# A change to a kernel

A Trainium2 kernel in raw Bass. Each change is traced through the code before it is run; then its result is given, and at the end why.

## The inputs

From the reference program:

~~~python
D_MODEL = 2048
BATCH = 1
SEQ = 256
DEPTH = 2
HEAD_DIM = 128
D_MIX = D_MODEL
N_HEADS_A = 10
N_HEADS_B = 6
N_HEADS_C = 8
N_HEADS_D = 8
IDX_HEADS = 16
IDX_DIM = 64
TOPK_MAX = 256
DILATED = ((128, 1), (512, 4), (2048, 16))
BLOCK = 128
ROPE_THETA = 10000.0
EPS = 1e-6
A_Q = N_HEADS_A * HEAD_DIM
IDX_Q = IDX_HEADS * IDX_DIM
B_W = N_HEADS_B * HEAD_DIM
C_W = N_HEADS_C * HEAD_DIM
D_W = N_HEADS_D * HEAD_DIM
SPLIT0 = (A_Q, HEAD_DIM, HEAD_DIM, IDX_Q, IDX_DIM, IDX_HEADS, B_W, B_W, B_W, D_MIX)
SPLIT1 = (C_W, C_W, C_W, D_W, D_W, D_W, N_HEADS_D, D_MIX)
IN0 = sum(SPLIT0)
IN1 = sum(SPLIT1)
F32 = jnp.float32
DEPTH_2 = 1
MIX_WIDTH = D_MODEL
NSA_HEADS = 8
NSA_KV_HEADS = 2
HEAD_DIM_2 = MIX_WIDTH // 2 // NSA_HEADS
NSA_WIDTH = NSA_HEADS * HEAD_DIM_2
GQA_GROUP = NSA_HEADS // NSA_KV_HEADS
KV_WIDTH = NSA_KV_HEADS * HEAD_DIM_2
ROPE_DIM = HEAD_DIM_2 // 4
ROPE_THETA_2 = 500000.0
CMP_LEN = 32
CMP_STRIDE = 16
CMP_HIDDEN = 2 * HEAD_DIM_2
SEL_LEN = 64
N_GATES = 3
def setup_inputs(seed=0):
    out = dict(first_inputs(seed))
    for name, value in second_inputs(seed + 1).items():
        if name != "x":
            out[name + "_2"] = value
    return out
def setup_inputs(seed=0):
    import zlib
    import numpy as np
    out = dict(_drawn_inputs(seed))
    spreads = {}
    factors = {'norm0': 3.512,
     'norm1': 4.839,
     'ff1_pre_g_2': 4.094,
     'ff1_post_g_2': 5.879,
     'mix_pre_g_2': 3.349,
     'mix_post_g_2': 13.265,
     'cmp_pos_k_2': 6.599,
     'nsa_gate_b_2': 46.309,
     'rg_b_a_2': 54.633,
     'rg_b_i_2': 40.988,
     'attn_out_g_2': 26.37,
     'rec_out_g_2': 26.669,
     'ff2_pre_g_2': 22.841,
     'ff2_post_g_2': 36.728,
     'ple_pre_g_2': 34.367,
     'ple_post_g_2': 25.248,
     'cmp_pos_v_2': 5.906,
     'conv_b_2': 4.946}
    for name, (base, spread) in spreads.items():
        noise = np.random.default_rng([zlib.crc32(name.encode()), seed]).standard_normal(out[name].shape)
        drawn = base * np.exp(spread * noise) if base else spread * noise
        out[name] = __import__('jax').numpy.asarray(drawn.astype(out[name].dtype))
    for name, factor in factors.items():
        out[name] = (out[name] * factor).astype(out[name].dtype)
    return out
~~~

## The kernel

This version passes the check below. Parts that the changes do not touch are left out, as marked.

~~~python
from contextlib import ExitStack
import numpy as np
import concourse.bass as bass
from concourse import mybir
F32 = mybir.dt.float32
F32R = mybir.dt.float32r
I32 = mybir.dt.int32
ACT = mybir.ActivationFunctionType
ALU = mybir.AluOpType
AX_X = mybir.AxisListType.X
P = 128
SEQ = 256
NT = SEQ // P
D = 2048
KC = D // P
BW = 512
UC = 4
UNIT = UC * BW
RAW = 4
PARTS = 2
DFF = 5632
FB = DFF // BW
# ... lines 23 to 25 left out
EPS = 1e-6
# ... lines 27 to 35 left out
ZQ, ZKC, ZVC, ZKS, ZVS, ZKW, ZVW, ZG, ZX, ZY = 0, 1024, 1280, 1536, 1792, 2048, 2304, 2560, 2584, 3608
# ... lines 37 to 45 left out
        both = np.stack([np.cos(ang), np.sin(ang)], 1).astype(np.float32)
# ... lines 47 to 65 left out
def build(nc, t):
    blocks, units_of, block_of = [], {}, {}
    def plan(w, c0, widths, chunks=KC):
        first = len(blocks)
        for width in widths:
            in_turn([(w, c0, width, [(k, min(UC, chunks - k)) for k in range(0, chunks, UC)])])
            c0 += width
        return first
    def plan_other(units):
        return in_turn([(None, 0, 0, [None] * units)])
    def in_turn(several, turns=None):
        first = len(blocks)
        blocks.extend((None,) + b for b in several)
        if turns is None:
            turns = [n for n, b in enumerate(several) for _ in b[3]]
        for n in turns:
            b = first + n
            units_of.setdefault(b, []).append(len(block_of))
            block_of[len(block_of)] = (b, len(units_of[b]) - 1)
        for b in range(first, len(blocks)):
            blocks[b] = (units_of[b][0],) + blocks[b][1:]
        return first
    def out_blocks(w):
        k = [(c, UC) for c in range(0, KC, UC)]
        first = in_turn([(w, 0, BW, k), (w, BW, BW, k)], [0, 1] * 4)
# ... lines 91 to 100 left out
    FF1 = plan_other(12 * FB)
    def quarter(chunks):
        return [(k, UC) for k in chunks]
# ... lines 104 to 110 left out
    MIX_Y = plan(t["w_in_2"], ZY + BW, [BW])
    MIX_Q = plan(t["w_in_2"], ZQ, [BW])
    MIX_WINDOW = plan(t["w_in_2"], ZKW, [BW])
    MIX_SELECTED = plan(t["w_in_2"], ZKS, [BW])
# ... lines 115 to 125 stand in the diff
    pair_of, drains_before, drains = {}, {}, [0, 0]
    for b in range(len(blocks)):
        if b not in (FF1, FF2):
            pair_of[b] = sum(drains) % 2
            drains_before[b] = drains[pair_of[b]]
# ... lines 131 to 138 stand in the diff
    with ExitStack() as ctx:
        def sb(name, shape, dt=F32):
            return ctx.enter_context(nc.sbuf_tensor(name, shape, dt))
# ... lines 142 to 144 left out
        with nc.sbuf_tensor("w_lo", [P, RAW, UNIT], F32R) as w_lo:
# ... lines 146 to 148 left out
        x_hi = sb("x_hi", [P, KC, SEQ], F32R)
        x_lo = sb("x_lo", [P, KC, SEQ], F32R)
# ... lines 151 to 162 left out
        with nc.sbuf_tensor("work", [P, 4096], F32) as work:
            pass
        with nc.sbuf_tensor("value_parts", [P, 2, 1024], F32R) as value_parts:
            pass
        scaled = sb("scaled", [P, 2, BW])
# ... lines 168 to 174 stand in the diff
        z2 = z[:, 0:2 * W2].rearrange("p (t n) -> p t n", t=NT)
        rot_a, rot_b = z[:, 13984:14752], z[:, 14752:15520]
        ik_twice = z[:, 15520:15776].rearrange("p (t n) -> p t n", t=NT)
        grow = z[:, 12288:14336]
        out2 = z[:, 2048:6144].rearrange("p (t n) -> p t n", t=NT)
# ... lines 180 to 186 stand in the diff
        probT = work[:, 2560:2944]
        rest_a = work[:, 2944:3456]
        rest_b = work[:, 3456:3840]
        GAIN = {"n0": 0, "n1": 16, "ff1": 32, "mix": 48, "attn": 64, "rec": 72, "ff2": 80, "ple": 96}
# ... lines 191 to 197 left out
        last_weighted = [z[:, o:o + 2 * BW].rearrange("p (t n) -> p t n", t=NT) for o in (0, 1024, 10752, 14336)]
# ... lines 199 to 219 left out
        out_gain = z[:, W2 + ZX:W2 + ZX + D]
# ... lines 221 to 245 left out
        parts_used = sem("parts_used")
        drained = [sem("even_drained"), sem("odd_drained")]
        st_scaled, st_turned, st_gained, st_hi, st_done = (
            sem(n) for n in ("chunks_scaled", "chunks_turned", "chunks_gained", "chunks_hi", "chunks_done"))
        root_ready, rstd_ready = sem("root_ready"), sem("rstd_ready")
        act_chain, dve_chain = sem("act_chain"), sem("dve_chain")
# ... lines 252 to 265 left out
        first_tile_done, tail_added, tail_squared, tail_based, tail_rooted = (
            sem(n) for n in ("first_tile_done", "tail_added", "tail_squared", "tail_based", "tail_rooted"))
        ff_tanh, ff_silu, hid_ready, added = (sem(n) for n in ("ff_tanh", "ff_silu", "hid_ready", "added"))
        strict_landed, p_landed, mix_landed = sem("strict_landed"), sem("p_landed"), sem("mix_landed")
# ... lines 270 to 273 left out
        made = {n: sem(n) for n in (
            "rec_x_turned", "rec_y_turned", "rec_padded", "rec_y_gelu", "rec_conv", "rec_r_product", "rec_r_tanh",
            "rec_log_a", "rec_a", "rec_i_product", "rec_i_tanh", "rec_square", "rec_root", "rec_out_squared",
            "rec_summed", "rec_norm_root", "rec_ready", "rec_hi", "rec_lo", "lam_exp",
# ... lines 278 to 284 stand in the diff
            if b < L0_GATE or (L1_QKV <= b < L1_GATE and b != L1_FORGET) or (MIX_COMPRESSED <= b < OUT_PART and b not in CMP):
# ... lines 286 to 292 stand in the diff
                drain_kind[b] = "gate"
            elif b < L1_QKV or L1_OUT <= b < FF1:
# ... lines 295 to 304 stand in the diff
                return z0[:, :, c0:c0 + width]
            if L1_QKV <= b < L1_OUT:
# ... lines 307 to 313 stand in the diff
            return res[:, :, c0:c0 + width]
        def added_before(no):
            return no * 4 * FB + 1
        def summed(b):
            return ps[:, 2 * pair_of[b]:2 * pair_of[b] + 2, 0:blocks[b][3]]
# ... lines 319 to 387 left out
        def _(sp):
# ... lines 389 to 411 left out
            def load_units(u0, u1):
                for u in range(u0, u1):
                    b, place = block_of[u]
                    _, w, c0, width, units = blocks[b]
                    j = u % RAW
                    if b in CMP:
                        w1 = t[("cmp_k_w1", "cmp_v_w1")[CMP.index(b)]]
                        load(u, j, raw[:, j, :].rearrange("p (l n) -> p l n", l=8),
                             w1[place * 1024:(place + 1) * 1024, :].rearrange("(l p) n -> p l n", p=P))
                    else:
                        k0, n = units[place]
                        load(u, j, slot(j, n, width),
                             w[k0 * P:(k0 + n) * P, c0:c0 + width].rearrange("(k p) n -> p k n", p=P))
# ... lines 425 to 467 left out
            def ff1_gain():
                sp.wait_ge(res_gained, 4)
# ... lines 470 to 472 left out
            sp.wait_ge(parts_used, end_unit[CMP[0]])
            for m, name in enumerate(("rg_w_a", "rg_w_i")):
                sp.dma_start(rg[:, m], t[name].rearrange("b i j -> i b j")).then_inc(mix_landed, 16)
            for m, name in enumerate(("cmp_k_w2", "cmp_v_w2")):
                sp.dma_start(cmp_w2[:, m], t[name].rearrange("(k p) n -> p k n", p=P)).then_inc(mix_landed, 16)
# ... lines 478 to 495 stand in the diff
                sp.wait_ge(res_updated, 24 + 4 + g + 1)
                c = slice(g * BW, (g + 1) * BW)
                sp.dma_start(t["out"][:, 1, c], res[:, 1, c]).then_inc(out_landed, 16)
            sp.wait_ge(out_landed, 80)
# ... lines 500 to 503 left out
        def _(pool):
            nc.gpsimd.memset(ones[:], 1.0).then_inc(made["const_made"], 1)
# ... lines 506 to 521 left out
        def _(pe):
            at = [0]
            def unit(u, j, k0, n, width, bank, first, last, x=(x_hi, x_lo), half=None):
# ... lines 525 to 527 left out
                for c in range(n) if half is None else range(half * n // 2, (half + 1) * n // 2):
# ... lines 529 to 532 left out
                    for tt in range(NT):
                        o = ps[:, bank + tt, 0:width]
                        s = slice(tt * P, (tt + 1) * P)
                        nc.tensor.matmul(o, x[0][:, k0 + c, s], hi[:, c, 0:width], start=first and c == 0, stop=False)
                        nc.tensor.matmul(o, x[0][:, k0 + c, s], lo[:, c, 0:width], start=False, stop=False)
                        m = nc.tensor.matmul(o, x[1][:, k0 + c, s], hi[:, c, 0:width], start=False,
# ... lines 539 to 545 stand in the diff
                for tt in range(NT):
                    if before:
                        before(tt)
# ... lines 549 to 554 stand in the diff
                                             stop=last and c == n - 1)
                    if signal and tt == 0:
                        m.then_inc(first_tile_done, 1)
                m.then_inc(parts_used, 1)
            def advance(n, x=(x_hi, x_lo)):
                for _ in range(n):
                    u = at[0]
                    b, place = block_of[u]
                    _, _, _, width, units = blocks[b]
                    if place == 0 and drains_before[b]:
                        pe.wait_ge(drained[pair_of[b]], drains_before[b])
                    unit(u, u % RAW, *units[place], width, 2 * pair_of[b], place == 0, place == len(units) - 1, x)
                    at[0] += 1
            def advance_half(half):
                u = at[0]
                b, place = block_of[u]
                _, _, _, width, units = blocks[b]
                if half == 0 and place == 0 and drains_before[b]:
# ... lines 573 to 586 stand in the diff
                def body(n, i, r):
                    pair = pair_of[b + r]
                    pe.wait_ge(drained[pair], i + drains_before[b + r])
                    for j, (k0, m) in enumerate(units):
# ... lines 591 to 605 left out
            def staged(name, g, groups=4):
                pe.wait_ge(st_done, turned_before[name] + 2 * min(g + 1, groups))
            def first_block(name, src, ready, next_unit, groups=4):
                turn_group(name, 0, src, ready)
                for g in range(4):
                    if g + 1 < groups:
# ... lines 612 to 618 stand in the diff
                        pe.wait_ge(st_done, turned_before[name] + s - 3)
                    for c in range(UC):
                        m = nc.tensor.transpose(ps[:, turn_bank(s), c * P:(c + 1) * P], src(s % 2, s // 2 * UC + c),
# ... lines 622 to 635 stand in the diff
                    if g:
                        turn_group(name, g - 1, src, ready)
                for g in range(4):
                    staged(name, g)
                    next_unit(g)
                    if g == 0:
                        turn_group(name, 3, src, ready)
            def of_res(tt, c):
# ... lines 644 to 651 stand in the diff
                    pe.wait_ge(qk_copied, n)
                for m, c0 in enumerate((q,) if keys_kept(n) else (q, k)):
# ... lines 654 to 657 left out
            def logits(n):
                kind = jobs[n][4]
# ... lines 660 to 686 left out
            def mix(n):
                zz, _, _, vv, _ = jobs[n]
# ... lines 689 to 697 left out
            def turn_y(layer, g):
                zz, c0 = ((z0, G0), (z1, G1))[layer]
# ... lines 700 to 827 left out
            def residual_ready(s):
                b = L0_OUT + s // 2
                pe.wait_ge(drained[pair_of[b]], drains_before[b] + 1)
# ... lines 831 to 835 left out
            pe.wait_ge(const_landed, ALL_CONST)
            pe.wait_ge(made["const_made"], 1)
# ... lines 838 to 849 stand in the diff
            def feed_forward(b, no, hname):
                u0 = first_unit[b]
                h0 = no * FB
# ... lines 853 to 899 left out
            def updated(no):
                return lambda s: pe.wait_ge(res_updated, 8 * no + s + 1)
            tiled_first_block("mix", of_res, updated(0), next_by_tile)
# ... lines 903 to 991 left out
            def turn_attention(s):
# ... lines 993 to 996 left out
                i.then_inc(st_turned, 1)
            for s in range(4):
                turn_attention(s)
                if s == 1:
# ... lines 1001 to 1018 stand in the diff
            chain = [0]
            norms = [0]
            tails, sums = [0], [0]
            both_loaded = [False]
            def link(ins):
                chain[0] += 1
                ins.then_inc(act_chain, 1)
                act.wait_ge(act_chain, chain[0])
# ... lines 1027 to 1037 left out
            def split_next(u):
                if u < N_UNITS:
                    split_hi(u, u % RAW)
            def drain(b):
                kind = drain_kind[b]
                if kind == "residual":
                    act.wait_ge(drained[pair_of[b]], drains_before[b] + 1)
                    if b >= L1_OUT:
# ... lines 1046 to 1055 stand in the diff
                    for tt in range(NT):
                        i = nc.scalar.activation(place_of(b)[:, tt], summed(b)[:, tt], ACT.Copy,
                                                 scale=rstd[:, tt:tt + 1])
                    i.then_inc(drained[pair_of[b]], 1)
                elif kind == "part":
                    for tt in range(NT):
                        i = nc.scalar.activation(out_part[:, tt], summed(b)[:, tt], ACT.Copy)
                    i.then_inc(drained[pair_of[b]], 1)
                elif kind == "output" and b == MIX_OUT + 2:
                    act.wait_ge(made["part_added"], 1)
# ... lines 1066 to 1077 left out
                    i.then_inc(gate_tanh, 1)
                elif kind == "tanh":
# ... lines 1080 to 1085 stand in the diff
                                         ACT.Gelu_apprx_tanh).then_inc(drained[pair_of[b]], 1)
            def squares(rows, sums, j, done=None):
# ... lines 1088 to 1092 left out
                else:
                    i.then_inc(done, 1)
                    act.wait_ge(done, j + 1)
# ... lines 1096 to 1099 left out
            def tail_sums(rows, j, factor=1.0):
                for tt in range(NT):
                    i = nc.scalar.activation(scaled[:, tt, 0:BW], rows[tt], ACT.Square, scale=factor * D ** -0.5,
                                             accum_out=post_ssq[:, tt, j:j + 1])
                i.then_inc(tail_squared, 1)
                sums[0] += 1
                act.wait_ge(tail_squared, sums[0])
            def tail_root_of(tt, row, factor=1.0):
                link(nc.scalar.activation(scaled[:, tt, 0:BW], row, ACT.Square, scale=factor * D ** -0.5,
                                          accum_out=post_ssq[:, tt, 3:4]))
                if tt == 0:
                    tails[0] += 1
                    act.wait_ge(tail_based, tails[0])
                nc.scalar.activation(tail_root[:, tt:tt + 1], post_ssq[:, tt, 3:4], ACT.Sqrt,
                                     bias=tail_base[:, tt:tt + 1]).then_inc(tail_rooted, 1)
            def res_block(j):
                return [res[:, tt, j * BW:(j + 1) * BW] for tt in range(NT)]
            def advance(n, held=False):
                for _ in range(n):
                    u = at[0]
                    if not held:
                        split_next(u + PARTS)
                    b, place = block_of[u]
                    if place == len(blocks[b][4]) - 1:
                        drain(b)
                    at[0] += 1
            def until(u):
                advance(u - at[0])
# ... lines 1128 to 1145 left out
            def res_norm(ready=None):
                def norm(g):
# ... lines 1148 to 1150 left out
                    if g == 3:
                        mean_of(next_ssq, 1.0 / D, EPS, root)
                        nc.scalar.activation(root, root, ACT.Sqrt).then_inc(root_ready, 1)
# ... lines 1154 to 1159 stand in the diff
                    if gain:
                        act.wait_ge(st_gained, gained_before[name] + s + 1)
                        nc.scalar.activation(dst, gained[:, s % 2], ACT.Copy).then_inc(st_hi, 1)
                    else:
                        act.wait_ge(st_turned, turned_before[name] + s + 1)
                        nc.scalar.activation(dst, ps[:, 6 + s % 2, :].rearrange("p (k n) -> p k n", k=UC),
                                             ACT.Copy).then_inc(st_hi, 1)
            def first_block(name, gain=True, norm=None, held=False):
# ... lines 1168 to 1174 left out
                for g in range(4):
                    if g < 3:
                        hi_group(name, g + 1, gain)
                    if name == "n0" and g == 0:
                        split_hi(1, 1)
# ... lines 1180 to 1187 stand in the diff
                        hi_group(name, g + 1)
                    advance(1)
            def last_and_first_block(name, norm, between=None):
# ... lines 1191 to 1204 left out
            def copy_qk(n):
                kind = jobs[n][4]
# ... lines 1207 to 1349 left out
            def feed_forward(b, no, hname):
# ... lines 1351 to 1382 left out
                splits(u + 10, 2, 3)
                hidden_hi(FB - 1, x_hi, 2)
# ... lines 1385 to 1396 stand in the diff
            tiled_first_block("mix", updated_norm(0))
            advance(2)
# ... lines 1399 to 1401 left out
            for m in range(2):
                act.wait_ge(made["cmp_summed"], m + 1)
                nc.scalar.activation(cmp_parts[m][0], cmp_x[m], ACT.Copy).then_inc(made["cmp_hi"], 1)
# ... lines 1405 to 1488 left out
            scale_attention(3)
            attention_hi(1)
# ... lines 1491 to 1518 stand in the diff
            chain = [0]
            norms = [0]
            tails = [0]
            V = nc.vector
            def link(ins):
                chain[0] += 1
                ins.then_inc(dve_chain, 1)
                dve.wait_ge(dve_chain, chain[0])
# ... lines 1527 to 1541 left out
            def drain(b):
                kind = drain_kind[b]
                done = lambda: dve.wait_ge(parts_used, end_unit[b])
# ... lines 1545 to 1548 left out
                elif kind == "output":
# ... lines 1550 to 1552 left out
                    if j == 2:
                        V.tensor_tensor(out_part, summed(b), out_part, ALU.add).then_inc(made["part_added"], 1)
                    dve.wait_ge(tail_squared, 3 + j + 1)
                    V.tensor_tensor(place_of(b), out_part if j == 2 else summed(b), gain_row(j, out_gain),
                                    ALU.mult).then_inc(drained[pair_of[b]], 1)
                elif kind == "gate":
                    skip = 8 if b == L1_FORGET else 0
# ... lines 1560 to 1575 stand in the diff
                if u < N_UNITS:
                    split_lo(u, u % RAW)
            def advance(n, held=False):
                for _ in range(n):
                    u = at[0]
                    if not held:
                        split_next(u + PARTS)
                    b, place = block_of[u]
                    if place == len(blocks[b][4]) - 1:
                        drain(b)
                    at[0] += 1
            def until(u):
                advance(u - at[0])
# ... lines 1589 to 1592 left out
            def tail_sum(eps):
                tails[0] += 1
                dve.wait_ge(tail_squared, 3 * tails[0])
                link(V.tensor_reduce(tail_base, post_ssq[:, :, 0:3], AX_X, ALU.add))
                V.tensor_scalar(tail_base, tail_base, eps, None, ALU.add).then_inc(tail_based, 1)
# ... lines 1598 to 1600 left out
            def reciprocal_root(dst=None):
# ... lines 1602 to 1643 left out
            def gain_tile(name, g, tt):
                s = 2 * g + tt
                dve.wait_ge(st_turned, turned_before[name] + s + 1)
                column = cols[:, GAIN[name] + g * UC:GAIN[name] + (g + 1) * UC]
                V.tensor_tensor(gained[:, tt], ps[:, turn_bank(s), :].rearrange("p (k n) -> p k n", k=UC),
                                column.unsqueeze(2).to_broadcast([P, UC, P]), ALU.mult).then_inc(st_gained, 1)
            def lo_tile(name, g, tt):
# ... lines 1651 to 1666 stand in the diff
                third()
                for g in range(4):
# ... lines 1669 to 1694 left out
            def add_output(src):
                def update(g, tt):
# ... lines 1697 to 1993 left out
            def feed_forward(b, no, hname):
# ... lines 1995 to 2012 left out
                def down_added(u, i, j):
                    dve.wait_ge(parts_used, u + (j + 1))
                    bank = 4 + 2 * (j % 2)
# ... lines 2016 to 2040 left out
                for j in range(4):
                    split_next(u + 10 + j)
                    down_added(u + 8, FB - 2, j)
                    if j == 2:
                        hidden_lo(FB - 1, x_hi, x_lo, 2)
                u = at[0] - 4
                dve.wait_ge(grow_landed, 32 * (no + 1))
# ... lines 2048 to 2059 stand in the diff
                        dve.wait_ge(parts_used, at[0])
# ... lines 2061 to 2079 stand in the diff
                i = V.tensor_scalar(ang[:, tt, :], cols[:, INV:INV + 16], pos_f[:, tt:tt + 1], None, ALU.mult)
            link(i)
            link(V.tensor_scalar(cyc, ang, float(np.float32(0.5 / np.pi)), ROUND, ALU.mult, ALU.add))
# ... lines 2083 to 2101 left out
            for m, pos in enumerate((POSK, POSV)):
                dve.wait_ge(made["cmp_turned"], m + 1)
                x = cmp_x[m].rearrange("p (l g c) -> p l g c", l=32, g=2)
                for g in range(2):
                    for half in range(2):
                        src = ps[:, 4 + m, g * SEQ:(g + 1) * SEQ].rearrange("p (c l) -> p l c", l=16)
# ... lines 2108 to 2202 left out
            def attention_gain(s):
                tt, g = s % 2, s // 2
                dve.wait_ge(st_turned, turned_before["attn"] + s + 1)
                column = cols[:, GAIN["attn"] + g * UC:GAIN["attn"] + (g + 1) * UC]
                V.tensor_tensor(gained[:, tt], ps[:, attn_bank(s), :].rearrange("p (k n) -> p k n", k=UC),
                                column.unsqueeze(2).to_broadcast([P, UC, P]), ALU.mult).then_inc(st_gained, 1)
            for g in range(2):
                for tt in range(NT):
                    attention_gain(2 * g + tt)
# ... lines 2212 to 2241 stand in the diff
                    dve.wait_ge(first_tile_done, 4)
                else:
                    dve.wait_ge(parts_used, first_unit[b] + 1)
# ... lines 2245 to 2296 left out
~~~

## The check

Each version is built for the chip and then run in the instruction-level simulator with its race detector on. The run must end, and the outputs must be finite and agree with the reference within bounds. A version can fail by a data race, a semaphore race, a deadlock, NaN or inf, wrong values, a read of memory that it has not written, or a refusal by the build. The simulator fills memory that was never written with NaN and refuses most reads of bytes that still belong to an earlier tile. The race detector takes semaphore waits and drains, with what follows from them, as order. Queue order serves between TensorE's matmuls and transposes, except in the row-tile case below; on another engine it does not order a compute instruction's write after an earlier compute instruction's read, whatever the distance. It also counts as data races, when nothing orders them, two engines on one PSUM bank and 32-partition quadrant, reads included; two matmuls from different row tiles of one tiling mode into one bank and quadrant; and two Pool instructions in which different Q7 cores both read or both write the same 16 partitions, the cores being counted from each operand's start partition. A wait on an engine's compute instruction covers its earlier compute instructions. Most reads of SBUF or PSUM bytes last written under another tensor's name are refused, padding included.

## Change 1, to the kernel above

~~~diff
--- before.py
+++ after.py
@@ -115,11 +115,14 @@
     MIX_Q2 = plan(t["w_in_2"], ZQ + BW, [BW])
     OUT_PART = in_turn([(t["w_out_2"], 2 * BW, BW, quarter((8, 12)))])
     MIX_OUT = in_turn([(t["w_out_2"], c * BW, BW, quarter((8, 12, 0, 4))) for c in range(2)], [0, 0, 1, 1, 0, 0, 1, 1])
-    in_turn([(t["w_out_2"], 2 * BW, BW, quarter((0, 4)))])
-    in_turn([(t["w_out_2"], 3 * BW, BW, quarter((8, 12, 0, 4)))])
+    in_turn([(t["w_out_2"], 2 * BW, BW, [(k, 2) for k in (0, 2, 4, 6)])])
+    in_turn([(t["w_out_2"], 3 * BW, BW, [(8, 2), (10, 2)] + quarter((12, 0, 4)))])
+    PROJ_AT_MIX = plan(t["w_ple_proj_2"], 2 * BW, [BW], 2)
     FF2 = plan_other(12 * FB)
+    PROJ_AT_FF = plan(t["w_ple_proj_2"], 0, [BW] * 2, 2)
     PLE_GATE = plan(t["w_ple_gate_2"], 0, [BW] * 4)
-    PLE_PROJ = plan(t["w_ple_proj_2"], 0, [BW] * 4, 2)
+    PROJ_LAST = plan(t["w_ple_proj_2"], 3 * BW, [BW], 2)
+    KEPT = {PROJ_AT_FF: 0, PROJ_AT_FF + 1: 1, PROJ_AT_MIX: 2}
     N_UNITS = len(block_of)
     first_unit = [b[0] for b in blocks]
     end_unit = [units_of[b][-1] + 1 for b in range(len(blocks))]
@@ -131,8 +134,8 @@
             drains[pair_of[b]] += 1
     turned_before, gained_before, n_turned, n_gained = {}, {}, 0, 0
     for name, steps, normed in (("n0", 8, True), ("y0", 8, False), ("n1", 8, True), ("y1", 8, False),
-                                ("ff1", 8, True), ("h1", 2 * FB, False), ("mix", 8, True), ("attn", 4, True),
-                                ("ff2", 8, True), ("h2", 2 * FB, False), ("ple", 8, True), ("p", 2, False)):
+                                ("ff1", 8, True), ("h1", 2 * FB, False), ("mix", 8, True), ("attn", 4, True), ("p", 2, False),
+                                ("ff2", 8, True), ("h2", 2 * FB, False), ("ple", 8, True)):
         turned_before[name], gained_before[name] = n_turned, n_gained
         n_turned += steps
         n_gained += steps if normed else 0
@@ -168,7 +171,10 @@
         gained = sb("gained", [P, 2, UC, P])
         h_hi = sb("h_hi", [P, UC, SEQ], F32R)
         h_lo = sb("h_lo", [P, UC, SEQ], F32R)
-        forget_rest = sb("forget_rest", [P, NT, SEQ])
+        with nc.sbuf_tensor("forget_rest", [P, NT, SEQ], F32) as forget_rest:
+            pass
+        p_hi = sb("p_hi", [P, 2, SEQ], F32R)
+        p_lo = sb("p_lo", [P, 2, SEQ], F32R)
         ps = ctx.enter_context(nc.psum_tensor("ps", [P, 8, BW], F32))
         z0 = z[:, 0:2 * W0].rearrange("p (t n) -> p t n", t=NT)
         z1 = z[:, 0:2 * W1].rearrange("p (t n) -> p t n", t=NT)
@@ -180,7 +186,7 @@
         silu = z[:, 0:1024].rearrange("p (t n) -> p t n", t=NT)
         hid = z[:, 1024:2048].rearrange("p (t n) -> p t n", t=NT)
         ple_gate = z[:, 6144:10240].rearrange("p (t n) -> p t n", t=NT)
-        p_in = z[:, 10240:10752].rearrange("p (t n) -> p t n", t=NT)
+        p_in = z[:, 11336:11848].rearrange("p (t n) -> p t n", t=NT)
         qkT = work[:, 0:1024].rearrange("p (b n) -> p b n", b=2)
         neg = work[:, 1024:1792].rearrange("p (b n) -> p b n", b=2)
         prob = work[:, 1792:2560].rearrange("p (b n) -> p b n", b=2)
@@ -278,7 +284,7 @@
             "cmp_turned", "cmp_summed", "cmp_hi", "cmp_lo", "cmp_hid_turned", "cmp_hidT_ready", "cmp_kv_made",
             "cmp_kv_ready", "cmp_negated", "cmp_probs", "cmp_weighted", "cmp_p_turned", "cmp_p_copied", "cmp_mixed",
             "cmp_added", "attn_squared", "attn_based", "attn_rooted", "attn_left", "attn_scaled", "angle_ready", "angle_sin", "nsa_gate_sum", "nsa_gate_tanh", "forget_sum", "forget_ln",
-            "part_kept", "part_added", "const_made")}
+            "part_kept", "part_added", "ple_gated", "const_made")}
         drain_kind = {}
         gate_no = {}
         for b in range(len(blocks)):
@@ -286,7 +292,9 @@
                 drain_kind[b] = "copy"
             elif b == OUT_PART:
                 drain_kind[b] = "part"
-            elif MIX_OUT <= b < FF2:
+            elif b in KEPT:
+                drain_kind[b] = "kept"
+            elif MIX_OUT <= b < PROJ_AT_MIX:
                 drain_kind[b] = "output"
             elif b < L0_OUT or b == L1_FORGET or L1_GATE <= b < L1_OUT:
                 gate_no[b] = len(gate_no) + 1
@@ -295,10 +303,8 @@
                 drain_kind[b] = "residual"
             elif b in CMP:
                 drain_kind[b] = "gelu"
-            elif PLE_GATE <= b < PLE_PROJ:
+            elif PLE_GATE <= b < PROJ_LAST:
                 drain_kind[b] = "tanh"
-            elif b >= PLE_PROJ:
-                drain_kind[b] = "gated"
         def place_of(b):
             _, _, c0, width, _ = blocks[b]
             if b < L0_OUT:
@@ -307,7 +313,9 @@
                 return z1[:, :, c0:c0 + width]
             if MIX_COMPRESSED <= b < OUT_PART:
                 return z2[:, :, c0:c0 + width]
-            if MIX_OUT <= b < FF2 or b >= PLE_PROJ:
+            if b in KEPT:
+                return last_weighted[KEPT[b]]
+            if MIX_OUT <= b < PROJ_AT_MIX or b == PROJ_LAST:
                 return out2[:, :, c0:c0 + width]
             if b >= PLE_GATE:
                 return ple_gate[:, :, c0:c0 + width]
@@ -478,18 +486,18 @@
             load_units(end_unit[CMP[0]] + 4, first_unit[OUT_PART])
             sp.wait_ge(made["rec_out_squared"], 1)
             sp.dma_start(out_gain, t["rows"][2:3, :].to_broadcast([P, D])).then_inc(grow_landed, 16)
-            load_units(first_unit[OUT_PART], first_unit[FF2])
+            load_units(first_unit[OUT_PART], first_unit[MIX_OUT] + 4)
+            sp.wait_ge(made["rec_lo"], 1)
+            sp.dma_start(p_in, t["p"]).then_inc(p_landed, 16)
+            load_units(first_unit[MIX_OUT] + 4, first_unit[FF2])
             def ff2_gain():
                 all_drained(sp, FF2)
                 load_gain(3)
-                sp.dma_start(p_in, t["p"]).then_inc(p_landed, 16)
             load_ff(FF2, t["ff2_w_gate"], t["ff2_w_up"], t["ff2_w_down"], ff2_gain)
-            for b in range(4):
-                load_block(PLE_GATE + b)
+            load_units(first_unit[PROJ_AT_FF], first_unit[PLE_GATE + 1])
             sp.wait_ge(grow_used, 2)
             load_gain(4)
-            for b in range(4):
-                load_block(PLE_PROJ + b)
+            load_units(first_unit[PLE_GATE + 1], N_UNITS)
             sp.wait_ge(res_updated, 24 + 4)
             sp.dma_start(t["out"][:, 0, :], res[:, 0, :]).then_inc(out_landed, 16)
             for g in range(4):
@@ -539,7 +547,8 @@
                                              stop=last and c == n - 1)
                 if half != 0:
                     m.then_inc(parts_used, 1)
-            def unit_by_tile(u, j, k0, n, width, bank, first, last, x=(x_hi, x_lo), before=None, signal=False):
+            def unit_by_tile(u, j, k0, n, width, bank, first, last, x=(x_hi, x_lo), before=None, mid=None,
+                             signal=False):
                 pe.wait_ge(parts_ready, u + 1)
                 hi = w_hi[:, j, :].rearrange("p (k n) -> p k n", k=UC)
                 lo = w_lo[:, j, :].rearrange("p (k n) -> p k n", k=UC)
@@ -549,6 +558,8 @@
                     o = ps[:, bank + tt, 0:width]
                     s = slice(tt * P, (tt + 1) * P)
                     for c in range(n):
+                        if mid and c == n // 2:
+                            mid(tt)
                         nc.tensor.matmul(o, x[0][:, k0 + c, s], hi[:, c, 0:width], start=first and c == 0, stop=False)
                         nc.tensor.matmul(o, x[0][:, k0 + c, s], lo[:, c, 0:width], start=False, stop=False)
                         m = nc.tensor.matmul(o, x[1][:, k0 + c, s], hi[:, c, 0:width], start=False,
@@ -573,14 +584,14 @@
                     pe.wait_ge(drained[pair_of[b]], drains_before[b])
                 unit(u, u % RAW, *units[place], width, 2 * pair_of[b], place == 0, place == len(units) - 1, half=half)
                 at[0] += half
-            def advance_by_tile(x=(x_hi, x_lo), before=None, signal=False):
+            def advance_by_tile(x=(x_hi, x_lo), before=None, mid=None, signal=False):
                 u = at[0]
                 b, place = block_of[u]
                 _, _, _, width, units = blocks[b]
                 if place == 0 and drains_before[b]:
                     pe.wait_ge(drained[pair_of[b]], drains_before[b])
                 unit_by_tile(u, u % RAW, *units[place], width, 2 * pair_of[b], place == 0, place == len(units) - 1, x,
-                             before, signal)
+                             before, mid, signal)
                 at[0] += 1
             def run(b, count):
                 u, _, _, width, units = blocks[b]
@@ -612,7 +623,7 @@
                         turn_group(name, g + 1, src, ready)
                     staged(name, g, groups)
                     next_unit(g)
-            def tiled_first_block(name, src, ready, next_unit):
+            def tiled_first_block(name, src, ready, next_unit, others=()):
                 def turn_tile(s):
                     ready(s)
                     if s >= 4:
@@ -622,14 +633,23 @@
                                                 ident[:])
                     m.then_inc(st_turned, 1)
                 turn_tile(0)
-                turn_tile(1)
+                for _ in others:
+                    advance(1, (p_hi, p_lo))
+                if others:
+                    turn_tile(1)
                 for g in range(4):
                     def before(tt):
-                        if tt and g < 3:
+                        if tt and 0 < g < 3:
                             turn_tile(2 * g + 2)
                             turn_tile(2 * g + 3)
                         pe.wait_ge(st_done, turned_before[name] + 2 * g + tt + 1)
-                    next_unit(g, before)
+                    def mid(tt):
+                        if tt == 0 and not others:
+                            turn_tile(1)
+                        elif tt:
+                            turn_tile(2)
+                            turn_tile(3)
+                    next_unit(g, before, mid if g == 0 else None)
             def last_and_first_block(name, src, ready, next_unit):
                 for g in range(4):
                     advance(1)
@@ -644,8 +664,8 @@
                 return res[:, tt, c * P:(c + 1) * P]
             def next_in_plan(g):
                 advance(1)
-            def next_by_tile(g, before):
-                advance_by_tile(before=before)
+            def next_by_tile(g, before, mid):
+                advance_by_tile(before=before, mid=mid)
             def turn_qk(n):
                 zz, q, k, _, _ = jobs[n]
                 if n:
@@ -838,12 +858,12 @@
             heads(16, 32)
             advance(4)
             def first_gate_unit(b):
-                def unit_of(g, before=None):
+                def unit_of(g, before=None, mid=None):
                     if g == 0:
                         pe.wait_ge(drained[1], drained_before(b, 1))
                     u = first_unit[b] + g
                     if before:
-                        unit_by_tile(u, u % RAW, g * UC, UC, BW, 2, g == 0, g == 3, before=before)
+                        unit_by_tile(u, u % RAW, g * UC, UC, BW, 2, g == 0, g == 3, before=before, mid=mid)
                     else:
                         unit(u, u % RAW, g * UC, UC, BW, 2, g == 0, g == 3)
                 return unit_of
@@ -1001,18 +1021,18 @@
                     pe.wait_ge(st_done, turned_before["attn"] + 2)
                     advance(1)
             pe.wait_ge(st_done, turned_before["attn"] + 4)
-            until(end_unit[MIX_OUT + 3] - 1)
-            advance_by_tile(signal=True)
-            tiled_first_block("ff2", of_res, updated(1), first_gate_unit(FF2))
-            feed_forward(FF2, 1, "h2")
-            tiled_first_block("ple", of_res, updated(2), next_by_tile)
-            advance(12)
+            until(first_unit[MIX_OUT + 3] + 1)
             pe.wait_ge(p_landed, 16)
             for s in range(2):
                 turn("p", s, [p_in[:, s, c * P:(c + 1) * P] for c in range(2)])
+            until(end_unit[MIX_OUT + 3] - 1)
+            advance_by_tile(signal=True)
             pe.wait_ge(st_done, turned_before["p"] + 2)
-            advance(3, (h_hi, h_lo))
-            advance_by_tile((h_hi, h_lo), signal=True)
+            tiled_first_block("ff2", of_res, updated(1), first_gate_unit(FF2), (PROJ_AT_MIX,))
+            feed_forward(FF2, 1, "h2")
+            tiled_first_block("ple", of_res, updated(2), next_by_tile, (PROJ_AT_FF, PROJ_AT_FF + 1))
+            advance(12)
+            advance_by_tile((p_hi, p_lo), signal=True)
         @block.scalar
         def _(act):
             at = [0]
@@ -1046,10 +1066,6 @@
                         squares(res_block(b - L1_OUT), post_ssq, b - L1_OUT, first_squared)
                     else:
                         squares(res_block(b - L0_OUT), next_ssq, b - L0_OUT)
-                if kind == "gated":
-                    act.wait_ge(drained[pair_of[b]], drains_before[b] + 1)
-                    tail_sums([place_of(b)[:, tt] for tt in range(NT)], b - PLE_PROJ)
-                if kind in ("residual", "gated"):
                     return
                 act.wait_ge(parts_used, end_unit[b])
                 if kind == "copy":
@@ -1080,6 +1096,14 @@
                     for tt in range(NT):
                         i = nc.scalar.activation(place_of(b)[:, tt], summed(b)[:, tt], ACT.Tanh,
                                                  scale=half_rstd[:, tt:tt + 1])
+                    i.then_inc(drained[pair_of[b]], 1)
+                    j = b - PLE_GATE
+                    if j:
+                        act.wait_ge(made["ple_gated"], j)
+                        tail_sums([out2[:, tt, (j - 1) * BW:j * BW] for tt in range(NT)], j - 1)
+                elif kind == "kept":
+                    for tt in range(NT):
+                        i = nc.scalar.activation(place_of(b)[:, tt], summed(b)[:, tt], ACT.Copy)
                     i.then_inc(drained[pair_of[b]], 1)
                 elif kind == "gelu":
                     nc.scalar.activation(cmp_hid[CMP.index(b)], ps[0:32, 2 * pair_of[b], 0:256],
@@ -1154,6 +1178,9 @@
                         norms[0] += 1
                         act.wait_ge(rstd_ready, norms[0])
                 return norm
+            def hi_tile(name, s):
+                act.wait_ge(st_gained, gained_before[name] + s + 1)
+                nc.scalar.activation(x_hi[:, 0:UC, s * P:(s + 1) * P], gained[:, s], ACT.Copy).then_inc(st_hi, 1)
             def hi_group(name, g, gain=True):
                 for s in (2 * g, 2 * g + 1):
                     dst = x_hi[:, g * UC:(g + 1) * UC, (s % 2) * P:(s % 2 + 1) * P]
@@ -1180,8 +1207,19 @@
                     if norm:
                         norm(g)
                     advance(1)
-            def tiled_first_block(name, norm):
-                hi_group(name, 0)
+            def tiled_first_block(name, norm, others=()):
+                hi_tile(name, 0)
+                if others:
+                    split_next(at[0] + PARTS)
+                if len(others) == 2:
+                    drain(others[0])
+                    at[0] += 1
+                hi_tile(name, 1)
+                if len(others) == 1:
+                    drain(others[0])
+                    at[0] += 1
+                elif others:
+                    advance(1)
                 for g in range(4):
                     norm(g)
                     if g < 3:
@@ -1385,12 +1423,15 @@
                 split_next(u + 13)
                 split_next(at[0] - 2)
                 for j in range(3):
-                    split_next(at[0] - 1 + j)
+                    if j < 2:
+                        split_next(at[0] - 1 + j)
                     act.wait_ge(added, added_before(no) + 4 * (FB - 1) + j + 1)
                     tail_sums([out2[:, tt, j * BW:(j + 1) * BW] for tt in range(NT)], j, 2.0)
                 for tt in range(NT):
                     act.wait_ge(tail_added, 2 * no + tt + 1)
                     tail_root_of(tt, out2[:, tt, 3 * BW:4 * BW], 2.0)
+                    if tt == 0:
+                        split_next(at[0] + 1)
             def updated_norm(no):
                 return res_norm(lambda g: act.wait_ge(res_updated, 8 * no + 2 * g + 2))
             feed_forward(FF1, 0, "h1")
@@ -1491,28 +1532,28 @@
             advance(1)
             attention_hi(2)
             attention_hi(3)
+            until(first_unit[MIX_OUT + 3] + 1)
+            for s in range(2):
+                act.wait_ge(st_turned, turned_before["p"] + s + 1)
+                nc.scalar.activation(p_hi[:, :, s * P:(s + 1) * P],
+                                     ps[:, 6 + s, 0:2 * P].rearrange("p (k n) -> p k n", k=2),
+                                     ACT.Copy).then_inc(st_hi, 1)
             until(end_unit[MIX_OUT + 3] - 1)
             split_next(at[0] + PARTS)
             act.wait_ge(first_tile_done, 2)
             tail_root_of(0, summed(MIX_OUT + 3)[:, 0])
-            act.wait_ge(parts_used, first_unit[FF2])
+            act.wait_ge(parts_used, end_unit[MIX_OUT + 3])
             tail_root_of(1, summed(MIX_OUT + 3)[:, 1])
             at[0] += 1
-            tiled_first_block("ff2", updated_norm(1))
+            tiled_first_block("ff2", updated_norm(1), (PROJ_AT_MIX,))
             feed_forward(FF2, 1, "h2")
-            tiled_first_block("ple", updated_norm(2))
+            tiled_first_block("ple", updated_norm(2), (PROJ_AT_FF, PROJ_AT_FF + 1))
             advance(12)
-            for s in range(2):
-                act.wait_ge(st_turned, turned_before["p"] + s + 1)
-                nc.scalar.activation(h_hi[:, 0:2, s * P:(s + 1) * P],
-                                     ps[:, 6 + s, 0:2 * P].rearrange("p (k n) -> p k n", k=2),
-                                     ACT.Copy).then_inc(st_hi, 1)
             nc.scalar.preload_act_table(ACT.Sqrt)
-            advance(3)
             at[0] += 1
             for tt in range(NT):
                 act.wait_ge(tail_added, 4 + tt + 1)
-                tail_root_of(tt, place_of(PLE_PROJ + 3)[:, tt])
+                tail_root_of(tt, place_of(PROJ_LAST)[:, tt])
         @block.vector
         def _(dve):
             at = [0]
@@ -1560,16 +1601,15 @@
                     dve.wait_ge(gate_tanh, gate_no[b])
                     V.scalar_tensor_tensor(place_of(b)[:, :, skip:], place_of(b)[:, :, skip:], 1.0,
                                            summed(b)[:, :, skip:], ALU.add, ALU.mult).then_inc(drained[pair_of[b]], 1)
-                elif kind == "gated":
-                    done()
-                    c0, width = blocks[b][2:4]
-                    V.scalar_tensor_tensor(place_of(b), ple_gate[:, :, c0:c0 + width], 1.0, summed(b), ALU.add,
-                                           ALU.mult).then_inc(drained[pair_of[b]], 1)
+                elif kind == "tanh" and b < PLE_GATE + 3:
                     dve.wait_ge(drained[pair_of[b]], drains_before[b] + 1)
+                    j = b - PLE_GATE
+                    c = slice(j * BW, (j + 1) * BW)
+                    V.scalar_tensor_tensor(out2[:, :, c], place_of(b), 1.0, last_weighted[j], ALU.add,
+                                           ALU.mult).then_inc(made["ple_gated"], 1)
+                    dve.wait_ge(made["ple_gated"], j + 1)
                     dve.wait_ge(grow_landed, 80)
-                    j = b - PLE_PROJ
-                    V.tensor_tensor(last_weighted[j], place_of(b), gain_row(j),
-                                    ALU.mult)
+                    V.tensor_tensor(last_weighted[j], out2[:, :, c], gain_row(j), ALU.mult)
             def gain_row(j, row=grow):
                 return row[:, j * BW:(j + 1) * BW].unsqueeze(1).to_broadcast([P, NT, BW])
             def split_next(u):
@@ -1651,16 +1691,21 @@
                 dve.wait_ge(st_hi, turned_before[name] + 2 * g + tt + 1)
                 c = (slice(None), slice(g * UC, (g + 1) * UC), slice(tt * P, (tt + 1) * P))
                 V.tensor_tensor(x_lo[c], gained[:, tt], x_hi[c].bitcast(F32), ALU.subtract).then_inc(st_done, 1)
-            def tiled_first_block(name, update, norm, first, second, third):
+            def tiled_first_block(name, update, norm, last, others, first, second, third):
+                last(0)
                 tail_rstd(0)
                 update(0, 0)
+                last(1)
+                gain_tile(name, 0, 0)
                 first()
+                if not others:
+                    lo_tile(name, 0, 0)
                 tail_rstd(1)
-                gain_tile(name, 0, 0)
                 update(0, 1)
-                lo_tile(name, 0, 0)
+                if others:
+                    lo_tile(name, 0, 0)
+                second()
                 gain_tile(name, 0, 1)
-                second()
                 lo_tile(name, 0, 1)
                 update(1, 0)
                 update(1, 1)
@@ -2048,12 +2093,12 @@
                 split_next(at[0] - 2)
                 for j in range(3):
                     down_added(u, FB - 1, j)
-                    split_next(at[0] - 1 + j)
+                    if j < 2:
+                        split_next(at[0] - 1 + j)
                     dve.wait_ge(added, added_before(no) + 4 * (FB - 1) + j + 1)
                     if j < 2:
                         weighted(j)
-                tail_sum(4 * EPS)
-                for tt in range(NT):
+                def last(tt):
                     if tt == 0:
                         dve.wait_ge(first_tile_done, 2 * no + 1)
                     else:
@@ -2061,19 +2106,23 @@
                     o = out2[:, tt, 3 * BW:4 * BW]
                     V.tensor_tensor(o, o, ps[:, 6 + tt, :], ALU.add).then_inc(tail_added, 1)
                     if tt == 0:
+                        tail_sum(4 * EPS)
                         weighted(2, (0,))
-                def first():
+                def second_tile():
                     weighted(2, (1,))
                 def third():
                     dve.wait_ge(tail_added, 2 * no + 2)
                     weighted(3).then_inc(grow_used, 1)
-                return first, third
+                return last, second_tile, third
             def nothing():
                 pass
-            first, third = feed_forward(FF1, 0, "h1")
+            last, second_tile, third = feed_forward(FF1, 0, "h1")
+            def first_parts_and_third():
+                split_next(at[0] + 1)
+                third()
             dve.wait_ge(res_ready, 1)
             ff_update = add_output(lambda g: ff_weighted[:, :, g * BW:(g + 1) * BW])
-            tiled_first_block("mix", ff_update, reciprocal_root, first, nothing, third)
+            tiled_first_block("mix", ff_update, reciprocal_root, last, False, second_tile, nothing, first_parts_and_third)
             advance(1)
             link(V.tensor_copy(pos_f, position[:]))
             for tt in range(NT):
@@ -2212,30 +2261,47 @@
                 for tt in range(NT):
                     lo_tile("attn", g, tt)
                 advance(1)
+            until(first_unit[MIX_OUT + 3] + 1)
+            for s in range(2):
+                dve.wait_ge(st_hi, turned_before["p"] + s + 1)
+                V.tensor_tensor(p_lo[:, :, s * P:(s + 1) * P],
+                                ps[:, 6 + s, 0:2 * P].rearrange("p (k n) -> p k n", k=2),
+                                p_hi[:, :, s * P:(s + 1) * P].bitcast(F32), ALU.subtract).then_inc(st_done, 1)
             until(end_unit[MIX_OUT + 3] - 1)
             split_next(at[0] + PARTS)
             at[0] += 1
             tail_sum(EPS)
-            def last_outputs():
+            def last_outputs(tt):
                 b = MIX_OUT + 3
-                for tt in range(NT):
-                    i = V.tensor_tensor(place_of(b)[:, tt], summed(b)[:, tt], out_gain[:, 3 * BW:4 * BW], ALU.mult)
-                i.then_inc(drained[pair_of[b]], 1)
+                if tt == 0:
+                    dve.wait_ge(first_tile_done, 2)
+                else:
+                    dve.wait_ge(parts_used, end_unit[b])
+                i = V.tensor_tensor(place_of(b)[:, tt], summed(b)[:, tt], out_gain[:, 3 * BW:4 * BW], ALU.mult)
+                if tt == 0:
+                    link(i)
+                else:
+                    i.then_inc(drained[pair_of[b]], 1)
+                    dve.wait_ge(drained[pair_of[b]], drains_before[b] + 1)
+            def another():
+                advance(1)
             tiled_first_block("ff2", add_output(lambda g: out2[:, :, g * BW:(g + 1) * BW]), reciprocal_root,
-                              nothing, last_outputs, nothing)
-            first, third = feed_forward(FF2, 1, "h2")
-            tiled_first_block("ple", ff_update, reciprocal_root, first, nothing, third)
+                              last_outputs, True, nothing, nothing, another)
+            last, second_tile, third = feed_forward(FF2, 1, "h2")
+            def second_projection():
+                split_next(at[0] + 1)
+            def second_tile_and_gate():
+                second_tile()
+                advance(1)
+            def third_and_gate():
+                third()
+                advance(1)
+            tiled_first_block("ple", ff_update, reciprocal_root, last, True, second_projection, second_tile_and_gate,
+                              third_and_gate)
             advance(12)
-            for s in range(2):
-                dve.wait_ge(st_hi, turned_before["p"] + s + 1)
-                V.tensor_tensor(h_lo[:, 0:2, s * P:(s + 1) * P],
-                                ps[:, 6 + s, 0:2 * P].rearrange("p (k n) -> p k n", k=2),
-                                h_hi[:, 0:2, s * P:(s + 1) * P].bitcast(F32), ALU.subtract).then_inc(st_done, 1)
-            advance(3)
-            split_next(at[0] + PARTS)
             at[0] += 1
             tail_sum(4 * EPS)
-            b = PLE_PROJ + 3
+            b = PROJ_LAST
             update = add_output(lambda g: last_weighted[g])
             for tt in range(NT):
                 if tt == 0:
~~~

### Trace

1. The diff in order:
   - Plan: MIX_OUT+2 becomes four 2-chunk units. MIX_OUT+3 becomes five units. PROJ_AT_MIX, PROJ_AT_FF (two blocks) and PROJ_LAST replace PLE_PROJ, and KEPT is new.
   - Step counts: "p" moves from last to after "attn".
   - SBUF: forget_rest is released, p_hi and p_lo are added, and p_in moves to z 11336:11848.
   - Semaphores, kinds, places: ple_gated, "kept", and last_weighted as the home of kept blocks.
   - SP: p is loaded within MIX_OUT, and the projection loads are reordered.
   - PE: `mid` in unit_by_tile, `others` in tiled_first_block, p transposed during MIX_OUT+3.
   - ACT: hi_tile, kept drains, tail sums inside the tanh drains, moved splits.
   - DVE: `last(tt)` is called by tiled_first_block before and between the tail_rstd calls. last_outputs is split by tile, and gating is done in the tanh drain.

2. Units of the changed blocks. MIX_OUT+2 covers k = 0,2,4,6 with two chunks each, thus 0..7. OUT_PART supplies 8..15. MIX_OUT+3 covers 8-9, 10-11, 12-15, 0-3, 4-7. All 16 chunks are covered once. The last unit has n = 4, and `stop=last and c == n - 1` falls on its last chunk. Block tables derive from the plan, so the extra units move every index on all engines together. This closes.

3. Does p_hi over forget_rest leave stale bytes? p_hi is [P, 2, 256] at 4 B, 2048 B, the same as forget_rest. ACT writes both 128-column halves (s = 0, 1) of p_hi, and DVE writes both halves of p_lo. PE waits `st_done, turned_before["p"] + 2` before the first projection. Every byte read is written under its own name. Growth is 2 KiB and the total cannot be formed.

4. Does p_in at 11336:11848 collide with last_weighted[2], which is z 10752:11776? Yes in bytes, but that block is PROJ_AT_MIX's kept output. ACT writes it after `act.wait_ge(parts_used, end_unit[b])`, behind the p transposes on the PE. Matmuls complete in program order on PE, so the reads of p_in are over. What used those bytes before the load lies in omitted lines.

5. Kept outputs in z 0:2048 share bytes with silu and hid. ACT drains PROJ_AT_FF after a PE unit that follows the last hid transposes, and those followed hid_ready. DVE reads last_weighted[j] after waiting for the tanh drain of PLE_GATE+j, a later ACT instruction than the kept drain. This closes for j = 0, 1, 2.

6. First use of the new pattern, "mix" with no others. PE turns tile 0, which needs res_updated 1. DVE runs last(0), tail_rstd(0), update(0,0), so that arrives.
   - DVE last(1) needs only the finished FF unit. gain_tile(0,0) then lo_tile(0,0) give st_done +1, which releases PE's `before(0)`.
   - `mid(0)` at c = 2 turns tile 1 after update(0,1). DVE gains and splits it and st_done is +2. PE's tile 1 starts, and `mid(1)` turns tiles 2 and 3 after update(1,0) and update(1,1).
   - ACT's hi_tile(0) follows tail_root_of(1), which needs tail_added from last(1), issued before DVE waits for st_hi. No cycle appears.

7. PSUM in the FF tails: last(0) and last(1) read banks 6 and 7 on DVE, add into out2 in SBUF, and raise tail_added. ACT squares `out2[:, tt, 3 * BW:4 * BW]`, not PSUM, after tail_added. The two engines do not meet on a bank there. tail_sum now sits inside last(0) after tail_added. ACT performs its Square for tile 0 first and then waits for tail_based, so no cycle.

8. The "ff2" tail differs: ACT reads PSUM itself. ACT has:
   `act.wait_ge(first_tile_done, 2)`
   `tail_root_of(0, summed(MIX_OUT + 3)[:, 0])`
   The first instruction of tail_root_of is a Square whose input is that row. With pair q = pair_of[MIX_OUT+3], it is bank 2q, all 128 partitions, columns 0:512.

9. DVE in the same phase: `tail_sum(EPS)`, then tiled_first_block, whose first line is `last(0)`. Here that is last_outputs(0):
   `dve.wait_ge(first_tile_done, 2)`
   `V.tensor_tensor(place_of(b)[:, tt], summed(b)[:, tt], out_gain[...], ALU.mult)`
   It reads the same bank 2q. Is it ordered with ACT's Square?
   - first_tile_done is raised by PE and frees both engines at the same moment.
   - tail_sum waits `tail_squared, 3 * tails[0]`, which the three tail_sums of blocks 0..2 reach, before ACT's Square of tile 0.
   - tail_based goes DVE to ACT, but ACT waits for it after the Square.
   - `link(i)` waits on DVE's own chain only.
   - ACT's own link on act_chain is not waited on by DVE.
   No edge in either direction orders the pair.

10. The old order for comparison: last_outputs was passed as `second`, called after tail_rstd(0) and tail_rstd(1). The body of tail_rstd is in an omitted line, but it consumes what ACT's Sqrt raises with tail_rooted, which comes after the linked Square. The change takes the PSUM read out from behind it. Whatever tail_rstd does, it now comes after last(0), so it cannot order last(0) behind the Square.

11. Tile 1 repeats this. DVE last(1) waits `parts_used, end_unit[b]` and reads bank 2q+1. ACT waits the same value and runs `tail_root_of(1, summed(MIX_OUT + 3)[:, 1])`. tail_rstd(0) can order only the root of tile 0, and ACT's Square of tile 1 comes after that.

12. Does a shared read matter? The Trainium skill's PSUM page says any two different engines on one bank and 32-partition quadrant at once raise PSUM_COLLISION, ScalarE read with VectorE read included. The check counts reads too. Both operands here span four quadrants of one bank.

13. Remaining places. PROJ_AT_MIX uses the opposite pair from MIX_OUT+3 by the alternation, so its matmuls stay off bank 2q. The p transposes' banks 6 and 7 are free after `st_done, turned_before["attn"] + 4`. In the tanh drain, ACT reads out2 of block j-1 after `ple_gated, j`, and DVE waits its own increment before reading out2 again. These close.

14. Weighing: nothing in the earlier phases (FF1, mix) was found to fail. The unordered ACT and DVE reads of bank 2q in the ff2 tail hold on every schedule, since the same PE semaphore value releases both and nothing else stands between them. The forecast is a data race by PSUM bank conflict at MIX_OUT+3's first tile, with the second tile alike.

Verdict before the run: it fails with a data race (chance of passing: 5 in 100).

### Result

The version failed with a data race.

~~~text
PsumBankConflict: PSUM bank conflict (core 0): DVE READ(ps) and the earlier Activation READ(ps) both use PSUM bank 2, partitions 0-31, and nothing orders them: the earlier instruction is Activation instruction #868 and engine DVE is only synchronized with Activation instructions through #867.
Prior Instruction I-12070 : ACT Activation wait:S[first_tile_done]>=2 out=[dt.float32@scaled_set:[[1024, 128], [1, 512]], dt.float32@st_set+339:[[448, 128], [1, 1]]] in=[dt.float32@ps_set+1024:[[4096, 128], [1, 512]], 0, 0.02209708691207961, 0] func=ActivationFunctionType.Square  update:S[act_chain]++1
Current Instruction I-14599 : DVE TensorTensor wait:S[first_tile_done]>=2 out=[dt.float32@z_set+3584:[[16448, 128], [1, 512]]] in=[dt.float32@ps_set+1024:[[4096, 128], [1, 512]], dt.float32@z_set+8752:[[16448, 128], [1, 512]]] op=AluOpType.mult  update:S[dve_chain]++1
~~~

## Trying a fix

Steps 8 and 9 found this fault: Activation #868 is ACT's Square and the DVE TensorTensor is last_outputs(0), both on bank 2 behind `first_tile_done` 2. Step 11's tile 1 repeats it. A `tail_rooted` wait per tile supplies the order and keeps the early output; earlier tails count two roots each.

~~~diff
--- before.py
+++ after.py
@@ -2278,4 +2278,5 @@
                 else:
                     dve.wait_ge(parts_used, end_unit[b])
+                dve.wait_ge(tail_rooted, 2 * tails[0] - 1 + tt)
                 i = V.tensor_tensor(place_of(b)[:, tt], summed(b)[:, tt], out_gain[:, 3 * BW:4 * BW], ALU.mult)
                 if tt == 0:
~~~

With `tails[0]` at 2, the waits are for 3 and 4, each raised by the Sqrt that follows that tile's linked Square. DVE's tail_sum has already raised tail_based, and the second root needs only the PE's last unit, so no cycle forms. A root counted in left-out lines would spoil the counts. The larger risk is a second fault that this race hid, likely in z or in the projection blocks. Chance of passing: 75 in 100.

The patched version passed the check.

The passing run confirms that the waits order both pairs of reads without a deadlock; the patched version was not run on a chip. It cures the fault and keeps the early output. Each read now waits for its tile's Sqrt, slightly later than the end of the Square, which is all that it needs; the overlap with the Square is given up. The count of two roots per earlier tail rests partly on left-out lines. The printed code shows no other place to mend.

## Why change 1 failed

The rule that decides the case is the check's: two engines on one PSUM bank and 32-partition quadrant need an order, reads included, and one PE increment that frees both gives none between them. Before the change these multiplies ran as `second`, after both `tail_rstd` calls, which likely wait for the roots. A run on a chip could go wrong as well: the Trainium skill's PSUM page measures PSUM_COLLISION and mostly wrong data for such colliding reads.

The trace in hindsight. The forecast was right, and steps 8 and 9 decided it. Step 10 places the old protection behind `tail_rstd`, whose body is left out, so its link to `tail_rooted` stays likely. Step 11's pair is not in the message; by the printed lines it lacks an order as well, and no run tested it alone. The pass of the patched version supports steps 4, 6 and 13, which lean partly on omitted lines.

To carry over. When a VectorE read of a PSUM row is moved ahead of a wait on ScalarE, check whether ScalarE accesses the same bank and quadrant with no other order between the two; a shared TensorE semaphore gives none, and two reads need an order too.
